# A change to a kernel

A Trainium2 kernel in Tile. Each change is traced through the code before it is run; then its result is given, and at the end why.

## The inputs

From the reference program:

~~~python
D_MODEL = 1024
BATCH = 1
SEQ = 512
DEPTH = 2
CHUNK = 64
Q_BLOCK = 128
N_A = DEPTH // 2
N_B = DEPTH - N_A
NORM_EPS = 1e-6
MLA_HEADS = D_MODEL // 128
MLA_NOPE = 128
MLA_ROPE = 64
MLA_V = 128
MLA_Q_LORA = (3 * D_MODEL) // 4
MLA_KV_LORA = D_MODEL // 2
MLA_THETA = 10000.0
MLA_GATE = MLA_HEADS * MLA_V
MLA_IN = MLA_Q_LORA + MLA_KV_LORA + MLA_ROPE + MLA_GATE
DIFF_HEADS = D_MODEL // 128
DIFF_QK = 64
DIFF_V = 2 * DIFF_QK
DIFF_ROT = DIFF_QK // 4
DIFF_THETA = 500000.0
DIFF_Q_WIDTH = DIFF_HEADS * 2 * DIFF_QK
DIFF_GATE = DIFF_HEADS * DIFF_V
DIFF_IN = DIFF_Q_WIDTH + DIFF_GATE
DIFF_KV = DIFF_HEADS * 2 * DIFF_QK + DIFF_HEADS * DIFF_V
kernel_name = "yoco_mla_diffattn_streaming_hybrid"
_drawn_inputs = setup_inputs
def setup_inputs(seed: int = 0) -> dict:
    key = jax.random.key(seed)
    ks = jax.random.split(key, 24)
    f32 = jnp.float32
    def w(k, shape, fan_in):
        return jax.random.normal(k, shape, f32) * (fan_in ** -0.5)
    def gain(k, shape):
        return 1.0 + 0.02 * jax.random.normal(k, shape, f32)
    x = jax.random.normal(ks[0], (BATCH, SEQ, D_MODEL), f32)
    start = jax.random.randint(ks[1], (BATCH, 1), 0, 4096, dtype=jnp.int32)
    positions = start + jnp.arange(SEQ, dtype=jnp.int32)[None, :]
    return {
        "x": x,
        "positions": positions,
        "a_pre_g": gain(ks[2], (N_A, D_MODEL)),
        "a_w_in": w(ks[3], (N_A, D_MODEL, MLA_IN), D_MODEL),
        "a_q_norm_g": gain(ks[4], (N_A, MLA_Q_LORA)),
        "a_w_uq": w(ks[5], (N_A, MLA_Q_LORA, MLA_HEADS * (MLA_NOPE + MLA_ROPE)), MLA_Q_LORA),
        "a_kv_norm_g": gain(ks[6], (N_A, MLA_KV_LORA)),
        "a_w_uk": w(ks[7], (N_A, MLA_KV_LORA, MLA_HEADS * MLA_NOPE), MLA_KV_LORA),
        "a_w_uv": w(ks[8], (N_A, MLA_KV_LORA, MLA_HEADS * MLA_V), MLA_KV_LORA),
        "a_w_o": w(ks[9], (N_A, MLA_HEADS * MLA_V, D_MODEL), MLA_HEADS * MLA_V),
        "a_post_g": gain(ks[10], (N_A, D_MODEL)),
        "b_kv_norm_g": gain(ks[11], (D_MODEL,)),
        "b_w_kv": w(ks[12], (D_MODEL, DIFF_KV), D_MODEL),
        "b_pre_g": gain(ks[13], (N_B, D_MODEL)),
        "b_w_in": w(ks[14], (N_B, D_MODEL, DIFF_IN), D_MODEL),
        "b_lambda": 0.1 * jax.random.normal(ks[15], (N_B, 4, DIFF_QK), f32),
        "b_subln_g": gain(ks[16], (N_B, DIFF_V)),
        "b_w_o": w(ks[17], (N_B, DIFF_HEADS * DIFF_V, D_MODEL), DIFF_HEADS * DIFF_V),
        "b_post_g": gain(ks[18], (N_B, D_MODEL)),
    }
def setup_inputs(seed=0):
    import zlib
    import numpy as np
    out = dict(_drawn_inputs(seed))
    spreads = {}
    factors = {'a_q_norm_g': 3.175,
     'a_post_g': 2.984,
     'b_kv_norm_g': 3.695,
     'b_pre_g': 3.72,
     'b_subln_g': 4.775,
     'b_post_g': 5.035}
    for name, (base, spread) in spreads.items():
        noise = np.random.default_rng([zlib.crc32(name.encode()), seed]).standard_normal(out[name].shape)
        drawn = base * np.exp(spread * noise) if base else spread * noise
        out[name] = __import__('jax').numpy.asarray(drawn.astype(out[name].dtype))
    for name, factor in factors.items():
        out[name] = (out[name] * factor).astype(out[name].dtype)
    return out
~~~

## The kernel

This version passes the check below. Parts that the changes do not touch are left out, as marked.

~~~python
import math
from contextlib import ExitStack
import numpy as np
import concourse.bacc as bacc
import concourse.bass as bass
import concourse.tile as tile
from concourse import mybir
from concourse.bass_utils import run_bass_kernel_spmd
from concourse.masks import make_identity
F32 = mybir.dt.float32
F32R = mybir.dt.float32r
I32 = mybir.dt.int32
AF = mybir.ActivationFunctionType
ALU = mybir.AluOpType
PSUM = bass.MemoryType.PSUM
DRAM = bass.MemoryType.DRAM
P = 128
S = 512
D = 1024
NT = S // P
KC = D // P
H = 8
EPS = 1e-6
NEG = -1e30
SCALE_A = (128 + 64) ** -0.5
SCALE_B = 64 ** -0.5
LAM_INIT = 0.8 - 0.6 * math.exp(-0.3 * 1)
OFF = [0, 128, 384, 768]
C_PRE, C_Q, C_KV, C_SUB = 0, 8, 14, 18
C_INV, C_SGN, C_ROT, C_REST = 19, 20, 21, 22
C_BKV, C_BPRE, NCOL = 23, 31, 39
SHUF_A = list(range(16, 32)) + list(range(16))
SHUF_B = list(range(8, 16)) + list(range(8)) + list(range(16, 32))
_TP = 2.0 * math.pi
def _short(v, bits):
    m, e = math.frexp(v)
    return math.floor(m * 2 ** bits) * 2.0 ** (e - bits)
PI1 = _short(_TP, 8)
PI2 = _short(_TP - PI1, 8)
PI3 = _short(_TP - PI1 - PI2, 8)
PI4 = _TP - PI1 - PI2 - PI3
WARM = 8
ROUND = 1.5 * 2 ** 23
def f(ap):
    return ap.bitcast(F32)
class Stream:
    def __init__(self, nc, raw, wh, wl):
        self.nc, self.rawp, self.pools = nc, raw, (wh, wl)
        self.units, self.raw, self.done = [], {}, {}
        self.n_load = self.n_split = self.n_get = 0
        self.eng = ("dve", "dve")
        self.first = {}
        self.tailed = set()
        self.cast = False
    def add(self, src, where=None, eng=None):
        self.units.append((src, where or self._tile, eng))
    def _tile(self, which, k):
        tag = ("wh", "wl")[which]
        return self.pools[which].tile([P, 1024], F32R, tag=tag, name=f"{tag}{k}")
    def load(self, upto):
        while self.n_load < min(upto, len(self.units)):
            k = self.n_load
            src = self.units[k][0]
            kc, m = src.shape[1], src.shape[2]
            t = self.first.pop(k) if k in self.first else self.rawp.tile([P, 1024], F32, tag="wr", name=f"wr{k}")
            v = t[:, :kc * m].rearrange("p (k m) -> p k m", k=kc)
            self.nc.sync.dma_start(v, src)
            self.raw[k] = v
            self.n_load += 1
    def split(self, upto):
        self.load(upto)
        while self.n_split < min(upto, len(self.units)):
            k = self.n_split
            to = [self.units[k][1](n, k) for n in range(2)]
            if to[0] is None:
                return
            raw = self.raw.pop(k)
            kc, m = raw.shape[1], raw.shape[2]
            if k in self.tailed:
                hi, lo = (t[:, None, :m + 64] for t in to)
                self.nc.vector.tensor_copy(hi[:, :, :m], raw)
                for a, o in ((0, lo[:, :, :m - 64]), (m - 64, hi[:, :, m:])):
                    v = slice(a, a + o.shape[2])
                    self.nc.vector.tensor_tensor(o, raw[:, :, v], f(hi[:, :, v]), op=ALU.subtract)
            else:
                hi, lo = (t[:, :kc * m].rearrange("p (k m) -> p k m", k=kc) for t in to)
                if self.cast:
                    self.nc.gpsimd.dma_start(hi, self.units[k][0])
                    self.nc.vector.tensor_tensor(lo, raw, f(hi), op=ALU.subtract)
                else:
                    split(self.nc, hi, lo, raw, *(self.units[k][2] or self.eng))
            self.done[k] = (hi, lo)
            self.n_split += 1
    def get(self):
        k = self.n_get
        self.split(k + 1)
        self.n_get += 1
        return self.done.pop(k)
    def ahead(self, n=2):
        self.load(self.n_get + n + 1)
        self.split(self.n_get + n)
def split(nc, hi, lo, src, eng="act", lo_eng="dve"):
    if eng == "act":
        nc.scalar.activation(hi, src, AF.Copy)
    elif eng == "pool":
        nc.gpsimd.tensor_scalar(hi, src, 1.0, 1.0, op0=ALU.mult, op1=ALU.mult)
    else:
        nc.vector.tensor_copy(hi, src)
    (nc.vector if lo_eng == "dve" else nc.gpsimd).tensor_tensor(lo, src, f(hi), op=ALU.subtract)
def body(tc, ins, outs, dbg=None):
    nc = tc.nc
    ctx = ExitStack()
    with ctx:
        _body(ctx, tc, nc, ins, outs, dbg or {})
def _body(ctx, tc, nc, ins, out, dbg):
    pool = lambda name, bufs, **k: ctx.enter_context(tc.tile_pool(name=name, bufs=bufs, **k))
# ... lines 117 to 127 left out
    drp = pool("dr", 1, space=DRAM)
    act, dve, gps, pe = nc.scalar, nc.vector, nc.gpsimd, nc.tensor
    def ps(name):
        return psp.tile([P, 512], F32, tag="ps", name=name)
    def big_t(name, dt=F32R):
        return big.tile([P, 8, 512], dt, tag="big", name=name)
    def hd_t(name, dt=F32R):
        return hd.tile([P, 512], dt, tag="hd", name=name)
    def tmp_t(name, dt=F32):
        return tmp.tile([P, 512], dt, tag="tmp", name=name)
    def tab_t(name):
        return tmp.tile([P, 512], F32, tag="tmp", name=name)
    def sm_t(name, n=4, bufs=None):
        return sm.tile([P, n], F32, tag=name, name=name, bufs=bufs)
    def dump(name, ap):
        if name in dbg:
            nc.sync.dma_start(dbg[name], ap)
    def mm3(o, w, x, first, last):
        pe.matmul(o, w[0], x[0], start=first, stop=False)
        pe.matmul(o, w[0], x[1], start=False, stop=False)
        pe.matmul(o, w[1], x[0], start=False, stop=last)
    cols = const.tile([P, NCOL], F32, name="cols")
# ... lines 150 to 153 left out
    def load_x(a, b):
        for kc in range(a, b):
            nc.sync.dma_start(xr[:, kc], ins["xT"][kc])
    def spare(which, k):
        if which:
            return epool.tile([P, 1280], F32R, tag="e", name=f"sp{k}_{which}")
        return ptp.tile([P, 1280], F32R, tag="pt", name=f"sp{k}_{which}")
    w1 = {}
    def add_wo(src):
        def second(p):
            ws.add(src[1, p], lambda which, k:
                   w1[which][:, 2 * p:2 * p + 2].rearrange("p a b -> p (a b)") if w1 else None)
        for p in range(3):
            ws.add(src[0, p])
            second(p)
        second(3)
        ws.add(src[0, 3])
    ws = Stream(nc, wrp, whp, wlp)
    ws.add(ins["w_g0"][0][:, :, :P])
    ws.add(ins["w_g0"][0][:, :, P:])
    for kc in range(1, KC):
        ws.add(ins["w_g0"][kc], spare if kc in (2, 3) else None)
    ws.tailed = set(range(1, KC + 1))
    for m in range(6):
        ws.add(ins["w_cq"][m])
    for m in range(8):
        ws.add(ins["w_za"][m])
    for n in range(2):
        for p in range(2):
            ws.add(ins["w_uv"][n, p])
    aorder = [("r", 0), ("q", 0), ("k", 0), ("k", 1), ("s", 0), ("q", 1), ("k", 2)]
    for h in range(H):
        aorder.append(("s", h + 1))
        if h + 2 < H and h % 2 == 0:
            aorder.append(("r", h + 2))
        aorder += [("q", h + 2), ("t", h), ("k", h + 3), ("p", h)] if h != 5 else [("t", h), ("q", h + 2), ("p", h)]
    aorder = [(nm, h) for nm, h in aorder if h < H]
    for nm, h in aorder:
        if nm in "rqk":
            ws.add({"r": ins["w_uqr"][h // 2], "q": ins["w_uqn"][h], "k": ins["w_uk"][h]}[nm])
    add_wo(ins["w_oa"])
    for n in range(2):
        for p in range(4):
            ws.add(ins["w_vb"][n, p], spare if n == 0 and p > 1 else None)
    border = [("k", 0), ("q", 0), ("k", 1), ("z", 0), ("s", 0), ("q", 1), ("k", 2), ("z", 1), ("z", 2), ("z", 3)]
    for h in range(H):
        border += [("s", h + 1), ("q", h + 2), ("t", h), ("k", h + 3)]
        border += [("z", z) for z in {1: [4], 3: [5], 5: [6, 7]}.get(h, [])]
        border.append(("p", h))
    border = [(nm, h) for nm, h in border if h < H]
    for nm, h in border:
        if nm in "kqz":
            ws.add(ins[f"w_{nm}b"][h], None, None if nm == "q" else ("pool", "pool"))
    add_wo(ins["w_ob"])
    wraw = big_t("wraw", F32).rearrange("p a b -> p (a b)")
    ws.first = {k: wraw[:, 576 * k - 576:576 * k] for k in range(2, 8)}
    ws.first[0], ws.first[1] = wraw[:, :P], wraw[:, P:576]
    load_x(0, 1)
    nc.sync.dma_start(cols, ins["cols"])
    ws.load(2)
    for kc in range(1, KC):
        load_x(kc, kc + 1)
        ws.load(kc + 2)
    nc.sync.dma_start(posi, bass.AP(ins["pos"].tensor, ins["pos"].offset, [[0, P], [1, S]]))
    ident = const.tile([P, P], F32, name="ident")
    make_identity(nc, ident)
    ones = const.tile([P, P], F32, name="ones")
    dve.memset(ones, 1.0)
    ones_r = const.tile([P, P], F32R, name="ones_r")
    gps.tensor_scalar(ones_r, ones, 1.0, 1.0, op0=ALU.mult, op1=ALU.mult)
    mask = const.tile([P, 512], F32, name="mask")
    gps.memset(mask, 0.0)
    gps.memset(mask[0:64, 448:512], NEG)
    ceps = const.tile([P, 2], F32, name="ceps")
    gps.memset(ceps[:, 0:1], EPS)
    gps.memset(ceps[:, 1:2], math.pi / 2)
    warm = ps("warm")
    for _ in range(WARM):
        pe.matmul(warm[:, :P], ones, ones, start=True, stop=True)
    eps_c, hpi_c = ceps[:, 0:1], ceps[:, 1:2]
    def col(c):
        return cols[:, c:c + 1]
    def rsqrt_rows(r, v2):
        act.activation(r, v2, AF.Ln, scale=2.0)
        act.activation(r, r, AF.Exp, scale=-0.5)
        t = tmp_t("nt")
        act.activation(t, r, AF.Square)
        dve.tensor_tensor(t, t, v2, op=ALU.mult)
        dve.scalar_tensor_tensor(r, t, 1.5, r, op0=ALU.subtract, op1=ALU.mult, reverse0=True)
    def rsqrt_cols(r, v2, n):
        act.activation(r, v2, AF.Ln, scale=2.0)
        act.activation(r, r, AF.Exp, scale=-0.5)
        t = sm_t(f"nt{n}", n)
        dve.tensor_tensor(t, r, r, op=ALU.mult)
        dve.tensor_tensor(t, t, v2, op=ALU.mult)
        dve.scalar_tensor_tensor(r, t, 1.5, r, op0=ALU.subtract, op1=ALU.mult, reverse0=True)
    acc_x = hd_t("acc_x", F32)
    g0 = [ps(f"g0_{m}") for m in range(5)]
    def exp_tables():
        tc.keep_in_program_order(act.preload_act_table_set("natural_log_exp_and_others"))
    def trig():
        tc.keep_in_program_order(act.preload_act_table_set("trig_and_small"))
        C, Sn, ang, n = tab_t("CA"), tab_t("SA"), tmp_t("ang"), tmp_t("n")
        posf = tmp_t("posf")
        dve.tensor_copy(posf, posi)
        dve.tensor_scalar(ang, posf, col(C_INV), None, op0=ALU.mult)
        dve.tensor_scalar(n, ang, 1.0 / _TP, ROUND, op0=ALU.mult, op1=ALU.add)
        dve.tensor_scalar(n, n, ROUND, None, op0=ALU.subtract)
        for part in (PI1, PI2, PI3, PI4):
            dve.scalar_tensor_tensor(ang, n, -part, ang, op0=ALU.mult, op1=ALU.add)
        dve.tensor_scalar(ang, ang, 3.1415925, -3.1415925, op0=ALU.min, op1=ALU.max)
        act.activation(Sn, ang, AF.Sin)
        act.activation(n, ang, AF.Abs)
        act.activation(C, n, AF.Sin, bias=hpi_c, scale=-1.0)
        dve.tensor_scalar(Sn, Sn, col(C_SGN), None, op0=ALU.mult)
        dve.tensor_scalar(C, C, col(C_ROT), col(C_REST), op0=ALU.mult, op1=ALU.add)
        other = []
        for t, name in ((C, "CB"), (Sn, "SB")):
            b = tab_t(name)
            for a in (0, 64):
                act.dma_start(b[a:a + 64], t[64:128])
            act.dma_start(t[64:128], t[0:64])
            other.append(b)
        return C, Sn, *other
    for kc in range(KC):
        for c in first if kc == 0 else [slice(0, 512)]:
            behind = act.activation(xh[:, kc, c], xr[:, kc, c], AF.Copy, scale=col(C_PRE + kc))
        dve.scalar_tensor_tensor(xl[:, kc], xr[:, kc], col(C_PRE + kc), f(xh[:, kc]),
                                 op0=ALU.mult, op1=ALU.subtract)
        g = [ws.get()]
        if kc == 0:
            g.append(ws.get())
        ws.ahead(3 if kc == 0 else 2)
        sq = acc_x if kc == 0 else hd_t("sqx", F32)
        with tc.issue_after(behind.ins):
            act.activation(sq, xr[:, kc], AF.Square)
        if kc:
            gps.tensor_tensor(acc_x, acc_x, sq, op=ALU.add)
        for m in range(5):
            gh, gl = g[1 if kc == 0 and m else 0]
            k = m - 1 if kc == 0 and m else m
            ms = slice(k * P, k * P + P)
            if kc == 0 and m == 0:
                for c in first:
                    pe.matmul(g0[m][:, c], gh[:, 0, ms], xh[:, kc, c], start=c is first[0], stop=False)
                pe.matmul(g0[m], gl[:, 0, ms], xh[:, kc], start=False, stop=False)
                pe.matmul(g0[m], gh[:, 0, ms], xl[:, kc], start=False, stop=False)
                continue
            if m == 4:
                for part in (xh, xl):
                    pe.matmul(g0[m], gh[:, 0, ms], part[:, kc], start=kc == 0 and part is xh, stop=kc == 7 and part is xl)
                continue
            mm3(g0[m], (gh[:, 0, ms], gl[:, 0, ms]), (xh[:, kc], xl[:, kc]), kc == 0, kc == 7)
    ws.cast = True
    def rope(src, C, Sn, shuf):
        a, b = tmp_t("ra"), tmp_t("rb")
        dve.stream_shuffle(b, src, shuf)
        dve.tensor_tensor(a, src, C, op=ALU.mult)
        gps.tensor_tensor(b, b, Sn, op=ALU.mult)
        dve.tensor_tensor(a, a, b, op=ALU.add)
        return a
# ... lines 315 to 321 left out
        wh, wl = ws.get()
        o = ps(f"cq{m}")
        for kc in range(KC):
            mm3(o, (wh[:, kc], wl[:, kc]), (xh[:, kc], xl[:, kc]), kc == 0, kc == KC - 1)
        act.activation(cqh[:, m], o, AF.Copy, scale=col(C_Q + m))
        sq = acc_q if m == 0 else tmp_t("sq")
# ... lines 328 to 337 left out
        sq = acc_kv if m == 0 else hd_t("sqkv", F32)
# ... lines 339 to 348 left out
    pe.matmul(ssx, ones_r, axh, start=True, stop=False)
    pe.matmul(ssx, ones_r, axl, start=False, stop=True)
# ... lines 351 to 356 left out
    pe.matmul(sskv, ones_r, akh, start=True, stop=False)
    pe.matmul(sskv, ones_r, akl, start=False, stop=True)
# ... lines 359 to 368 left out
    zg = big_t("za", F32)
    def za(m):
        wh, wl = ws.get()
        o = ps(f"za{m}")
        for kc in range(KC):
            mm3(o, (wh[:, kc], wl[:, kc]), (xh[:, kc], xl[:, kc]), kc == 0, kc == KC - 1)
        dve.tensor_tensor(zg[:, m], o, rx, op=ALU.mult)
        ws.ahead()
# ... lines 377 to 386 left out
    CA, SA, CB, SB = trig()
# ... lines 388 to 408 left out
    stacks = {}
    qk = {}
    def proj_a(nm, h):
        n, (xa, xb) = (4, (cnh, cnl)) if nm == "k" else (6, (cqh, cql))
        wh, wl = ws.get()
        o = ps(f"{nm}a{h}")
        for kc in range(n):
            mm3(o, (wh[:, kc], wl[:, kc]), (xa[:, kc], xb[:, kc]), kc == 0, kc == n - 1)
        if nm == "r":
            r = rope(o, CA, SA, SHUF_A)
            for g in range(2):
                st = hd_t(f"qs{h + g}")
                hi, lo = st[64 * g:64 * g + 64], st[64 - 64 * g:128 - 64 * g]
                rr = r[64 * g:64 * g + 64]
                act.activation(hi, rr, AF.Copy)
                dve.tensor_tensor(lo, rr, f(hi), op=ALU.subtract)
                stacks[h + g] = st
        else:
            hi, lo = hd_t(f"{nm}nh{h}"), hd_t(f"{nm}nl{h}")
            split(nc, hi, lo, o)
            qk[nm, h] = (hi, lo)
        ws.ahead()
    def softmax_part(h, tags, srcs, nscale):
        e = [epool.tile([P, 1280], F32, tag="e", name=f"e{tag}{h}") for tag in tags]
        st = [[sm_t(n + tag) for n in ("mx", "l", "ri")] for tag in tags]
        for i in range(NT):
            n = P * (i + 1)
            one = slice(i, i + 1)
            for et, (mx, l, _), src in zip(e, st, srcs):
                ev = et[:, OFF[i]:OFF[i] + n]
                o = src(i)
                last = dve.tensor_tensor_reduce(
                    out=ev, in0=o[:, :n], in1=mask[:, 512 - n:], op0=ALU.add, op1=ALU.min, scalar=-3 * NEG,
                    scale=nscale if isinstance(nscale, float) else nscale[:, one], accum_out=mx[:, one])
                act.activation(ev, ev, AF.Exp, bias=mx[:, one], scale=-1.0, accum_out=l[:, one])
        behind[h] = last.ins
        for _, l, ri in st:
            dve.reciprocal(ri, l)
        return [(et, x[2]) for et, x in zip(e, st)]
    behind = {}
    es = {}
    def scores_a(h):
        (qh, ql), (kh, kl) = qk.pop(("q", h)), qk.pop(("k", h))
        st = stacks.pop(h)
        def src(i):
            n = P * (i + 1)
            ti = slice(i * P, i * P + P)
            o = ps(f"sa{h}_{i}")
            mm3(o[:, :n], (qh[:, ti], ql[:, ti]), (kh[:, :n], kl[:, :n]), True, False)
            pe.matmul(o[:, :n], st[:, ti], krh[:, :n], start=False, stop=False)
            pe.matmul(o[:, :n], st[:, ti], krl[:, :n], start=False, stop=True)
            return o
        (e, ri), = softmax_part(h, "a", [src], nsB)
        for i in range(NT):
            ev = e[:, OFF[i]:OFF[i] + P * (i + 1)]
            gps.tensor_scalar(ev, ev, ri[:, i:i + 1], 1.0, op0=ALU.mult, op1=ALU.mult)
        es[h] = e
    PT = [(0, 0), (512, 1), (1024, 2), (896, 3)]
    def transposes(h):
        e = es.pop(h)
        b = [ps(f"pt{h}_{k}") for k in range(3)]
        where = [(b[0], 0), (b[1], 0), (b[2], 0), (b[1], 384)]
        for i in range(NT):
            for j in range(i + 1):
                t, o = where[j]
                pe.transpose(t[:, o + (i - j) * P:o + (i - j) * P + P],
                             e[:, OFF[i] + j * P:OFF[i] + j * P + P], ident)
        ph = ptp.tile([P, 1280], F32R, tag="pt", name=f"pth{h}")
        pl = ptp.tile([P, 1280], F32R, tag="pt", name=f"ptl{h}")
        for k, (o, n) in enumerate(((0, 512), (512, 512), (1024, 256))):
            split(nc, ph[:, o:o + n], pl[:, o:o + n], b[k][:, :n])
        return ph, pl
    def pv(h, p):
        o = ps(f"o{h}")
        hs = slice((h % 4) * P, (h % 4) * P + P)
        for j in range(NT):
            n = 512 - P * j
            off = PT[j][0]
            rhs = (p[0][:, off:off + n], p[1][:, off:off + n])
            v = (vh[:, 2 * j + h // 4, hs], vl[:, 2 * j + h // 4, hs])
            mm3(o[:, P * j:], v, rhs, j == 0, j == NT - 1)
        return o
    def gate_a(h, o):
        dve.tensor_tensor(zg[:, h], o, zg[:, h], op=ALU.mult)
    def split_og(zg, ogh, ogl, hs):
        for h in hs:
            split(nc, ogh[:, h], ogl[:, h], zg[:, h])
    def wo_half0(w, h, tiles):
        ogh, ogl = st["og"]
        for i in tiles:
            ti = slice(i * P, i * P + P)
            mm3(st["acc"][i], (ogh[:, h, ti], ogl[:, h, ti]), (w[0][:, h % 2], w[1][:, h % 2]), h == 0, h == H - 1)
    def wo_half1(o, i, w1, ogh, ogl, hs, c=slice(0, 512)):
        ti = slice(i * P, i * P + P)
        for h in hs:
            mm3(o[:, :c.stop - c.start], (ogh[:, h, ti], ogl[:, h, ti]), (w1[0][:, h, c], w1[1][:, h, c]), h == 0, h == H - 1)
    def rows(src, name, new=lambda n: hd_t(n, F32)):
        t = [new(name + "0"), new(name + "1")]
        for n in range(2):
            nc.sync.dma_start(t[n], src[n])
        return t
    def bcast_row(src, name):
        return rows([bass.AP(src.tensor, src.offset + 512 * n, [[0, P], [1, 512]]) for n in range(2)], name, tab_t)
    half_mean = math.sqrt(0.5 / D)
    def inv_norm(r, halves, junk):
        ss, v2 = sm_t("ss", 3), sm_t("v2", 1)
        for n, o in enumerate(halves):
            act.activation(junk[n], o, AF.Square, scale=half_mean, accum_out=ss[:, n:n + 1])
        for n in range(2, len(halves)):
            dve.tensor_tensor(ss[:, 0:1], ss[:, 0:1], ss[:, n - 1:n], op=ALU.add)
        n = len(halves) - 1
        dve.scalar_tensor_tensor(v2, ss[:, 0:1], 0.5 * EPS, ss[:, n:n + 1], op0=ALU.add, op1=ALU.add)
        rsqrt_cols(r, v2, 1)
    v3 = lambda a: a.rearrange("p (k t) -> p k t", k=4)
    def j3(a, like):
        return v3(a) if len(like.shape) == 3 else a[:, :like.shape[1]]
    def post(parts, done=None):
        r = sm_t("r", 1)
        inv_norm(r, [o for o, _, _, _ in parts], [j3(tmp_t("sq"), o) for o, _, _, _ in parts])
        for o, g, _, t in parts:
            dve.tensor_tensor(t, o, g, op=ALU.mult)
        for n, (_, _, res, t) in enumerate(parts):
            dve.scalar_tensor_tensor(res, t, r, res, op0=ALU.mult, op1=ALU.add)
            if done:
                done(n)
    st = {}
    def wo_pair(q):
        w = ws.get()
        for h in (2 * q, 2 * q + 1):
            wo_half0(w, h, range(NT))
        ws.ahead()
        for _ in range(2 if q == 2 else 1):
            ws.get()
            ws.ahead()
    pe_order = lambda: tc.manual_schedule(engines={mybir.EngineType.PE})
    def wo_end(norm, done, cut=False):
        w = ws.get()
        wo_tile(0, range(2))
        norm(6)
        split_og(zg, *st["og"], [6])
        wo_tile(0, range(2, 5))
        norm(7)
        split_og(zg, *st["og"], [7])
        wo_tile(0, range(5, 7))
        wo_half0(w, 6, range(NT))
        for i in range(NT):
            wo_half0(w, 7, [i])
            if cut and i == NT - 1:
                st["o1", i] = [ps(f"wo1_{i}_{k}")[:, :256] for k in range(2)]
                for o, c in zip(st["o1", i], LAST):
                    wo_half1(o, i, st["w1"], *st["og"], range(H), c)
            else:
                wo_tile(i, range(H) if i else [7])
            if i == 0:
                ws.ahead()
            done(i)
    LAST = [slice(0, 256), slice(256, 512)]
    def wo_tile(i, hs):
        if hs[0] == 0:
            st["o1", i] = ps(f"wo1_{i}")
        wo_half1(st["o1", i], i, st["w1"], *st["og"], hs)
    def attention(order, zg, proj, scores, norm, after):
        pt = {}
        for nm, h in order:
            if nm == "s":
                scores(h)
            elif nm == "t":
                if h == 6:
                    st["og"] = big_t("ogh"), big_t("ogl")
                    with tc.issue_after(behind[6]):
                        split_og(zg, *st["og"], range(5))
                    w1[0], w1[1] = st["w1"] = big_t("w1h"), big_t("w1l")
                    st["acc"] = [ps(f"wo0_{i}") for i in range(NT)]
                    wo_pair(0)
                pt[h] = transposes(h)
                if h == 6:
                    norm(5)
                    split_og(zg, *st["og"], [5])
                    wo_pair(1)
                if h == 7:
                    wo_pair(2)
            elif nm == "p":
                if 0 < h < 6:
                    norm(h - 1)
                after(h, pv(h, pt.pop(h)))
            else:
                proj(nm, h)
    attention(aorder, zg, proj_a, scores_a, lambda h: None, gate_a)
    hT1h, hT1l, hTf = big_t("hT1h"), big_t("hT1l"), big_t("hTf", F32)
    hdr = drp.tile([NT, 2, P, 512], F32, name="hdr")
    hrows = {}
    def chain_a(i, o1):
        res = xrows[i]
        ts = [hTf[:, 4 * n:4 * n + 4, i * P:i * P + P] for n in range(2)]
        post([(v3(o), v3(g), v3(x), t) for o, g, x, t in zip((st["acc"][i], o1), g_a, res, ts)])
        r = sm_t("rh", 1)
        inv_norm(r, [v3(a) for a in res], ts)
        for n in range(2):
            gps.dma_start(hdr[i, n], res[n])
            gps.tensor_scalar(ts[n], v3(res[n]), r, 1.0, op0=ALU.mult, op1=ALU.mult)
        hrows[i] = ts
    gkv_b = cols[:, C_BKV:C_BKV + 8]
    hps = {}
    def trans_h(i):
        hh = hrows.pop(i)
        hps[i] = [ps(f"hT{i}_{n}") for n in range(2)]
        for n, o in enumerate(hps[i]):
            for j in range(4):
                pe.transpose(o[:, j * P:j * P + P], hh[n][:, j], ident)
    def evac_h(i):
        ti = slice(i * P, i * P + P)
        for n, o in enumerate(hps.pop(i)):
            ov = o.rearrange("p (k t) -> p k t", k=4)
            ks = slice(4 * n, 4 * n + 4)
            act.activation(hTf[:, ks, ti], ov, AF.Copy)
            t = tmp_t("hg").rearrange("p (k t) -> p k t", k=4)
            dve.tensor_tensor(t, ov, gkv_b[:, ks].unsqueeze(2).to_broadcast([P, 4, P]), op=ALU.mult)
            split(nc, hT1h[:, ks, ti], hT1l[:, ks, ti], t)
    vb = {}
    def v_evac(i, n, o):
        split(nc, vb["h"][:, 2 * i + n], vb["l"][:, 2 * i + n], o)
    def vb_half0():
# ... lines 631 to 643 left out
    def done_a(i):
        if i == 0:
            w1.clear()
        if i > 1:
            trans_h(i - 2)
        chain_a(i, st["o1", i])
        if i > 1:
            evac_h(i - 2)
        wv.append(ws.get())
        if i < 2:
            ws.ahead()
    g_a = bcast_row(ins["a_post_g"], "ga")
    xrows = [rows([ins["x"][i, n] for n in range(2)], f"xr{i}") for i in range(NT)]
    with pe_order():
        wo_end(lambda h: None, done_a)
        vb_half0()
    vh, vl = vb["h"], vb["l"]
    hT2h, hT2l = big_t("hT2h"), big_t("hT2l")
    lam = tmp_t("lam")[:, :256].rearrange("p (a b) -> p a b", a=4)
    act.dma_start(lam, bass.AP(ins["lam"].tensor, ins["lam"].offset, [[0, P], [64, 4], [1, 64]]))
    lt, ls = tmp_t("lt"), sm_t("ls", 4, 1)
    for k in range(2):
        dve.tensor_tensor(lt[:, 64 * k:64 * k + 64], lam[:, 2 * k], lam[:, 2 * k + 1], op=ALU.mult)
        dve.tensor_reduce(ls[:, k:k + 1], lt[:, 64 * k:64 * k + 64], op=ALU.add, axis=mybir.AxisListType.X)
    act.activation(ls[:, 0:2], ls[:, 0:2], AF.Exp)
    dve.tensor_tensor(ls[:, 2:3], ls[:, 0:1], ls[:, 1:2], op=ALU.subtract)
    dve.tensor_scalar(ls[:, 2:3], ls[:, 2:3], LAM_INIT, None, op0=ALU.add)
    lam_c = ls[:, 2:3]
    dve.tensor_scalar(ls[:, 3:4], col(C_SUB), 1.0 - LAM_INIT, None, op0=ALU.mult)
    gsub = ls[:, 3:4]
    o = [ps(f"vb1_{i}") for i in range(NT)]
    for p in range(4):
        wh, wl = ws.get()
        for kc in (2 * p, 2 * p + 1):
            act.activation(hT2h[:, kc], hTf[:, kc], AF.Copy, scale=col(C_BPRE + kc))
            dve.scalar_tensor_tensor(hT2l[:, kc], hTf[:, kc], col(C_BPRE + kc), f(hT2h[:, kc]),
                                     op0=ALU.mult, op1=ALU.subtract)
        for i in range(NT):
            ti = slice(i * P, i * P + P)
            for j in range(2):
                kc = 2 * p + j
                mm3(o[i], (hT1h[:, kc, ti], hT1l[:, kc, ti]), (wh[:, j], wl[:, j]), kc == 0, kc == KC - 1)
        ws.ahead()
    for i in range(NT):
        v_evac(i, 1, o[i])
    zg = big_t("zb", F32)
    qkb = {}
    def big_proj(h, nm, act_in):
        wh, wl = ws.get()
        o = ps(f"{nm}b{h}")
        for kc in range(KC):
            mm3(o, (wh[:, kc], wl[:, kc]), (act_in[0][:, kc], act_in[1][:, kc]), kc == 0, kc == KC - 1)
        return o
    def proj_b(nm, h):
        act_in = (hT1h, hT1l) if nm == "k" else (hT2h, hT2l)
        r = rope(big_proj(h, nm, act_in), CB, SB, SHUF_B)
        both = [hd_t(f"{nm}{g}") for g in range(2)]
        low = hd_t(f"{nm}l") if nm == "k" else None
        for g, t in enumerate(both):
            own, other = (slice(64 * n, 64 * n + 64) for n in (g, 1 - g))
            act.activation(t[own], r[own], AF.Copy)
            if nm == "q":
                dve.tensor_tensor(t[other], r[own], f(t[own]), op=ALU.subtract)
            else:
                act.activation(t[other], r[own], AF.Copy)
                dve.tensor_tensor(low[own], r[own], f(t[own]), op=ALU.subtract)
        qkb[nm, h] = (both, low)
        ws.ahead()
    def proj_z(h):
        o = big_proj(h, "z", (hT2h, hT2l))
        act.activation(zg[:, h], o, AF.Copy)
        ws.ahead()
    def silu(a, b):
        act.activation(zg[:, a:b], zg[:, a:b], AF.Silu)
        exp_tables()
    def proj_of(nm, h):
        if nm != "z":
            return proj_b(nm, h)
        proj_z(h)
        if h == 3:
            silu(0, 4)
    def scores_b(h):
        (kb, kl), (qb, _) = qkb.pop(("k", h)), qkb.pop(("q", h))
        second = {}
        def src(i):
            n = P * (i + 1)
            ti = slice(i * P, i * P + P)
            os = [ps(f"sb{h}_{g}_{i}") for g in range(2)]
            for g in range(2):
                pe.matmul(os[g][:, :n], qb[g][:, ti], kb[g][:, :n], start=True, stop=False)
            for g in range(2):
                rs = slice(64 * g, 64 * g + 64)
                pe.matmul(os[g][:, :n], qb[g][rs, ti], kl[rs, :n], start=False, stop=True)
            second[i] = os[1]
            return os[0]
        (e1, r1), (e2, r2) = softmax_part(h, "bc", [src, second.get], -SCALE_B)
        dve.tensor_scalar(r2, r2, lam_c, None, op0=ALU.mult)
        for i in range(NT):
            w = slice(OFF[i], OFF[i] + P * (i + 1))
            gps.tensor_scalar(e2[:, w], e2[:, w], r2[:, i:i + 1], 1.0, op0=ALU.mult, op1=ALU.mult)
            dve.scalar_tensor_tensor(e1[:, w], e1[:, w], r1[:, i:i + 1], e2[:, w],
                                     op0=ALU.mult, op1=ALU.subtract)
        es[h] = e1
    ob = {}
    def subln_sq(h, o):
        sq = tmp_t("sqo")
        if h < H - 1:
            s2 = tmp_t("sqo2")
            act.activation(sq[0:64], o[0:64], AF.Square)
            act.activation(s2[0:64], o[64:128], AF.Square)
            dve.tensor_tensor(sq[0:64], sq[0:64], s2[0:64], op=ALU.add)
            ob[h] = tmp_t("sqs", F32R)
            act.activation(ob[h][0:64], sq[0:64], AF.Copy)
            dve.tensor_tensor(ob[h][64:128], sq[0:64], f(ob[h][0:64]), op=ALU.subtract)
        else:
            act.activation(sq, o, AF.Square)
            ob[h] = sq
        dve.scalar_tensor_tensor(zg[:, h], o, gsub, zg[:, h], op0=ALU.mult, op1=ALU.mult)
    def subln(h):
        b = ps(f"ssb{h}")
        pe.matmul(b, ones_r if h < H - 1 else ones, ob.pop(h), start=True, stop=True)
        rs = tmp_t("rs")
        act.activation(rs, b, AF.Ln, bias=eps_c, scale=1.0 / 128)
        act.activation(rs, rs, AF.Exp, scale=-0.5)
        (dve if h > 4 else gps).tensor_tensor(zg[:, h], zg[:, h], rs, op=ALU.mult)
    def after_b(h, o):
        subln_sq(h, o)
        if h in (3, 5):
            silu(h + 1, h + 3)
    attention(border, zg, proj_of, scores_b, subln, after_b)
    def done_b(i):
        if i == NT - 1:
            o = [(0, slice(0, 512), st["acc"][i])] + [(1, c, t) for c, t in zip(LAST, st["o1", i])]
        else:
            o = [(n, slice(0, 512), t) for n, t in enumerate((st["acc"][i], st["o1", i]))]
        og = tmp_t("og0"), tmp_t("og1")
        def store(k):
            n, c, _ = o[k]
            nc.sync.dma_start(out[i, n][:, c], hb[i][n][:, c])
        post([(t, g_b[n][:, c], hb[i][n][:, c], og[n][:, c]) for n, c, t in o], store)
    g_b = bcast_row(ins["b_post_g"], "gb")
    hb = [rows([hdr[i, n] for n in range(2)], f"hr{i}") for i in range(NT)]
    with pe_order():
        wo_end(subln, done_b, True)
_PERM = np.concatenate([np.arange(0, 16), np.arange(32, 48), np.arange(16, 32), np.arange(48, 64)])
def _mt(w):
    k, n = w.shape
    return w.reshape(k // P, P, n // P, P).transpose(2, 1, 0, 3)
def _half(w):
    k = w.shape[0]
    return w.reshape(k // 256, 2, P, 2, 512).transpose(3, 0, 2, 1, 4)
def arrange(inputs):
    a = {k: np.asarray(v) for k, v in inputs.items()}
    x = a["x"][0]
    win, uq, wkv, binw = a["a_w_in"][0], a["a_w_uq"][0], a["b_w_kv"], a["b_w_in"][0]
    kr = win[:, 1280:1344][:, _PERM]
    g0 = np.concatenate([win[:, 768:1280], kr], axis=1)
    uq = uq.reshape(768, H, 192)
    d = {}
    d["xT"] = x.T.reshape(KC, P, S)
    d["x"] = x.reshape(NT, P, 2, 512).transpose(0, 2, 1, 3)
    d["pos"] = a["positions"].reshape(S)
    d["w_g0"] = g0.reshape(KC, P, 1, 576)
    d["w_cq"] = _mt(win[:, :768])
    d["w_za"] = _mt(win[:, 1344:])
    d["w_uqn"] = _mt(uq[:, :, :128].reshape(768, 1024))
    d["w_uqr"] = _mt(uq[:, :, 128:][:, :, _PERM].reshape(768, 512))
    d["w_uk"] = _mt(a["a_w_uk"][0])
    d["w_uv"] = _half(a["a_w_uv"][0])
    d["w_oa"] = _half(a["a_w_o"][0])
    d["w_kb"] = _mt(wkv[:, :1024])
    d["w_vb"] = _half(wkv[:, 1024:])
    d["w_qb"] = _mt(binw[:, :1024])
    d["w_zb"] = _mt(binw[:, 1024:])
    d["w_ob"] = _half(a["b_w_o"][0])
    d["a_post_g"] = a["a_post_g"][0]
    d["b_post_g"] = a["b_post_g"][0]
    d["lam"] = a["b_lambda"][0]
    r = np.arange(P)
    inva = (10000.0 ** (-np.arange(0, 64, 2, dtype=np.float64) / 64)).astype(np.float32)
    invb = (500000.0 ** (-np.arange(0, 16, 2, dtype=np.float64) / 16)).astype(np.float32)
    rot = (r % 64) < 16
    cols = np.zeros((P, NCOL), np.float32)
    for c, g in ((C_PRE, a["a_pre_g"][0]), (C_Q, a["a_q_norm_g"][0]), (C_KV, a["a_kv_norm_g"][0]),
                 (C_SUB, a["b_subln_g"][0]), (C_BKV, a["b_kv_norm_g"]), (C_BPRE, a["b_pre_g"][0])):
        g = g.reshape(-1, P).T
        cols[:, c:c + g.shape[1]] = g
    a_rows = r < 64
    cols[:, C_INV] = np.where(a_rows, inva[((r // 32) % 2) * 16 + r % 16], np.where(rot, invb[r % 8], 0.0))
    cols[:, C_SGN] = np.where(a_rows, np.where(r % 32 < 16, -1.0, 1.0),
                              np.where(rot, np.where(r % 16 < 8, -1.0, 1.0), 0.0))
    cols[:, C_ROT] = a_rows | rot
    cols[:, C_REST] = ~(a_rows | rot)
    d["cols"] = cols
    return {k: np.ascontiguousarray(v) for k, v in d.items()}
def build(nc, d, dbg=None):
    ins = {k: nc.dram_tensor(f"in_{k}", v.shape, mybir.dt.from_np(v.dtype), kind="ExternalInput").ap()
           for k, v in d.items()}
    out = nc.dram_tensor("out", (NT, 2, P, 512), F32, kind="ExternalOutput").ap()
    dd = {k: nc.dram_tensor("dbg_" + k, s, F32, kind="ExternalOutput").ap() for k, s in (dbg or {}).items()}
    with tile.TileContext(nc, schedule_with_timeline_sim=True) as tc:
        body(tc, ins, out, dd)
def kernel(**inputs):
    d = arrange(inputs)
    nc = bacc.Bacc("TRN2", target_bir_lowering=False, num_devices=1)
    build(nc, d)
    r = run_bass_kernel_spmd(nc, [{f"in_{k}": v for k, v in d.items()}], core_ids=[0])
    o = np.asarray(r.results[0]["out"]).reshape(NT, 2, P, 512)
    return np.ascontiguousarray(o.transpose(0, 2, 1, 3)).reshape(1, S, D)
~~~

## The check

Each version is built for the chip and then run in the instruction-level simulator with its race detector on. The run must end, and the outputs must be finite and agree with the reference within bounds. A version can fail by a data race, a semaphore race, a deadlock, NaN or inf, wrong values, a read of memory that it has not written, or a refusal by the build. The simulator fills memory that was never written with NaN and refuses most reads of bytes that still belong to an earlier tile. Tile gives a tile its slot at its first write; tiles of one tag take their slots in the order in which the code first writes them, while other ready work may be reordered; a deadlock over slots is found when the kernel is built.

## Change 1, to the kernel above

~~~diff
--- before.py
+++ after.py
@@ -27,10 +27,9 @@
 LAM_INIT = 0.8 - 0.6 * math.exp(-0.3 * 1)
 OFF = [0, 128, 384, 768]
 C_PRE, C_Q, C_KV, C_SUB = 0, 8, 14, 18
-C_INV, C_SGN, C_ROT, C_REST = 19, 20, 21, 22
-C_BKV, C_BPRE, NCOL = 23, 31, 39
+C_INV, C_SGN = 19, 20
+C_BKV, C_BPRE, NCOL = 21, 29, 37
 SHUF_A = list(range(16, 32)) + list(range(16))
-SHUF_B = list(range(8, 16)) + list(range(8)) + list(range(16, 32))
 _TP = 2.0 * math.pi
 def _short(v, bits):
     m, e = math.frexp(v)
@@ -195,15 +194,11 @@
     for n in range(2):
         for p in range(4):
             ws.add(ins["w_vb"][n, p], spare if n == 0 and p > 1 else None)
-    border = [("k", 0), ("q", 0), ("k", 1), ("z", 0), ("s", 0), ("q", 1), ("k", 2), ("z", 1), ("z", 2), ("z", 3)]
-    for h in range(H):
-        border += [("s", h + 1), ("q", h + 2), ("t", h), ("k", h + 3)]
-        border += [("z", z) for z in {1: [4], 3: [5], 5: [6, 7]}.get(h, [])]
-        border.append(("p", h))
-    border = [(nm, h) for nm, h in border if h < H]
-    for nm, h in border:
-        if nm in "kqz":
-            ws.add(ins[f"w_{nm}b"][h], None, None if nm == "q" else ("pool", "pool"))
+    dense = [("k", m) for m in range(5)] + [("q", m) for m in range(5)]
+    beside = ([("z", m) for m in range(4)] + [("k", m) for m in range(5, 8)] + [("q", m) for m in range(5, 8)]
+              + [("z", m) for m in range(4, 8)])
+    for nm, m in dense + beside:
+        ws.add(ins[f"w_{nm}b"][m])
     add_wo(ins["w_ob"])
     wraw = big_t("wraw", F32).rearrange("p a b -> p (a b)")
     ws.first = {k: wraw[:, 576 * k - 576:576 * k] for k in range(2, 8)}
@@ -266,7 +261,6 @@
         act.activation(n, ang, AF.Abs)
         act.activation(C, n, AF.Sin, bias=hpi_c, scale=-1.0)
         dve.tensor_scalar(Sn, Sn, col(C_SGN), None, op0=ALU.mult)
-        dve.tensor_scalar(C, C, col(C_ROT), col(C_REST), op0=ALU.mult, op1=ALU.add)
         other = []
         for t, name in ((C, "CB"), (Sn, "SB")):
             b = tab_t(name)
@@ -288,7 +282,7 @@
         with tc.issue_after(behind.ins):
             act.activation(sq, xr[:, kc], AF.Square)
         if kc:
-            gps.tensor_tensor(acc_x, acc_x, sq, op=ALU.add)
+            dve.tensor_tensor(acc_x, acc_x, sq, op=ALU.add)
         for m in range(5):
             gh, gl = g[1 if kc == 0 and m else 0]
             k = m - 1 if kc == 0 and m else m
@@ -428,7 +422,7 @@
             split(nc, hi, lo, o)
             qk[nm, h] = (hi, lo)
         ws.ahead()
-    def softmax_part(h, tags, srcs, nscale):
+    def softmax_part(h, tags, srcs, nscale, gap=None):
         e = [epool.tile([P, 1280], F32, tag="e", name=f"e{tag}{h}") for tag in tags]
         st = [[sm_t(n + tag) for n in ("mx", "l", "ri")] for tag in tags]
         for i in range(NT):
@@ -441,6 +435,8 @@
                     out=ev, in0=o[:, :n], in1=mask[:, 512 - n:], op0=ALU.add, op1=ALU.min, scalar=-3 * NEG,
                     scale=nscale if isinstance(nscale, float) else nscale[:, one], accum_out=mx[:, one])
                 act.activation(ev, ev, AF.Exp, bias=mx[:, one], scale=-1.0, accum_out=l[:, one])
+            if gap and i == 1:
+                gap()
         behind[h] = last.ins
         for _, l, ri in st:
             dve.reciprocal(ri, l)
@@ -671,106 +667,154 @@
     lam_c = ls[:, 2:3]
     dve.tensor_scalar(ls[:, 3:4], col(C_SUB), 1.0 - LAM_INIT, None, op0=ALU.mult)
     gsub = ls[:, 3:4]
-    o = [ps(f"vb1_{i}") for i in range(NT)]
-    for p in range(4):
-        wh, wl = ws.get()
-        for kc in (2 * p, 2 * p + 1):
-            act.activation(hT2h[:, kc], hTf[:, kc], AF.Copy, scale=col(C_BPRE + kc))
-            dve.scalar_tensor_tensor(hT2l[:, kc], hTf[:, kc], col(C_BPRE + kc), f(hT2h[:, kc]),
-                                     op0=ALU.mult, op1=ALU.subtract)
+    def vb_half1():
+        o = [ps(f"vb1_{i}") for i in range(NT)]
+        for p in range(4):
+            wh, wl = ws.get()
+            for kc in (2 * p, 2 * p + 1):
+                act.activation(hT2h[:, kc], hTf[:, kc], AF.Copy, scale=col(C_BPRE + kc))
+                dve.scalar_tensor_tensor(hT2l[:, kc], hTf[:, kc], col(C_BPRE + kc), f(hT2h[:, kc]),
+                                         op0=ALU.mult, op1=ALU.subtract)
+            for i in range(NT):
+                ti = slice(i * P, i * P + P)
+                for j in range(2):
+                    kc = 2 * p + j
+                    mm3(o[i], (hT1h[:, kc, ti], hT1l[:, kc, ti]), (wh[:, j], wl[:, j]), kc == 0, kc == KC - 1)
+            ws.ahead()
         for i in range(NT):
-            ti = slice(i * P, i * P + P)
-            for j in range(2):
-                kc = 2 * p + j
-                mm3(o[i], (hT1h[:, kc, ti], hT1l[:, kc, ti]), (wh[:, j], wl[:, j]), kc == 0, kc == KC - 1)
-        ws.ahead()
-    for i in range(NT):
-        v_evac(i, 1, o[i])
+            v_evac(i, 1, o[i])
     zg = big_t("zb", F32)
-    qkb = {}
-    def big_proj(h, nm, act_in):
-        wh, wl = ws.get()
-        o = ps(f"{nm}b{h}")
-        for kc in range(KC):
-            mm3(o, (wh[:, kc], wl[:, kc]), (act_in[0][:, kc], act_in[1][:, kc]), kc == 0, kc == KC - 1)
-        return o
-    def proj_b(nm, h):
-        act_in = (hT1h, hT1l) if nm == "k" else (hT2h, hT2l)
-        r = rope(big_proj(h, nm, act_in), CB, SB, SHUF_B)
-        both = [hd_t(f"{nm}{g}") for g in range(2)]
-        low = hd_t(f"{nm}l") if nm == "k" else None
-        for g, t in enumerate(both):
-            own, other = (slice(64 * n, 64 * n + 64) for n in (g, 1 - g))
-            act.activation(t[own], r[own], AF.Copy)
-            if nm == "q":
-                dve.tensor_tensor(t[other], r[own], f(t[own]), op=ALU.subtract)
-            else:
-                act.activation(t[other], r[own], AF.Copy)
-                dve.tensor_tensor(low[own], r[own], f(t[own]), op=ALU.subtract)
-        qkb[nm, h] = (both, low)
-        ws.ahead()
-    def proj_z(h):
-        o = big_proj(h, "z", (hT2h, hT2l))
-        act.activation(zg[:, h], o, AF.Copy)
-        ws.ahead()
+    rotated = {}
+    scratch = {nm: drp.tile([2 * H, 2, 64, 512], F32, name=f"{nm}dr") for nm in "qk"}
+    def to_scratch(nm, hs, rs, src):
+        parts = hd_t(f"{nm}sh"), hd_t(f"{nm}sl")
+        split(nc, *parts, src)
+        for n, t in enumerate(parts):
+            nc.sync.dma_start(scratch[nm][hs, n, rs], f(t[:]))
+    def rotate(nm, x1, x2):
+        for n, (c, s, op) in enumerate(((x1, x2, ALU.subtract), (x2, x1, ALU.add))):
+            a, b = tmp_t("ra"), tmp_t("rb")
+            dve.tensor_tensor(a, c, CB, op=ALU.mult)
+            dve.tensor_tensor(b, s, SB, op=ALU.mult)
+            dve.tensor_tensor(a, a, b, op=op)
+            to_scratch(nm, slice(0, 2 * H), slice(8 * n, 8 * n + 8), a)
     def silu(a, b):
         act.activation(zg[:, a:b], zg[:, a:b], AF.Silu)
         exp_tables()
-    def proj_of(nm, h):
-        if nm != "z":
-            return proj_b(nm, h)
-        proj_z(h)
-        if h == 3:
-            silu(0, 4)
-    def scores_b(h):
-        (kb, kl), (qb, _) = qkb.pop(("k", h)), qkb.pop(("q", h))
+    def evac(nm, m, o):
+        if nm == "z":
+            act.activation(zg[:, m], o, AF.Copy)
+            if m in (3, 5, 7):
+                silu({3: 0, 5: 4, 7: 6}[m], m + 1)
+        elif m == 0:
+            rotated[nm] = o
+        elif m == 1:
+            rotate(nm, rotated.pop(nm), o)
+        else:
+            g, t = divmod(m - 2, 3)
+            to_scratch(nm, slice(8 * g, 8 * g + 8), slice(16 + 16 * t, 32 + 16 * t), o)
+    def unit(nm, m):
+        x = (hT1h, hT1l) if nm == "k" else (hT2h, hT2l)
+        w = ws.get()
+        o = ps(f"{nm}b{m}")
+        for kc in range(KC):
+            if kc == KC // 2:
+                yield
+            mm3(o, (w[0][:, kc], w[1][:, kc]), (x[0][:, kc], x[1][:, kc]), kc == 0, kc == KC - 1)
+        ws.ahead()
+        evac(nm, m, o)
+        yield
+    halves = (None for nm, m in beside for _ in unit(nm, m))
+    def fill(n):
+        for _ in range(n):
+            next(halves)
+    heads = {}
+    def load_head(h):
+        for g in range(2):
+            q, kh, kl = (hd_t(f"{n}{g}") for n in ("q", "kh", "kl"))
+            nc.sync.dma_start(f(q[:]), scratch["q"][2 * h + g].rearrange("n r t -> (n r) t"))
+            for n, t in enumerate((kh, kl)):
+                nc.sync.dma_start(f(t[:]), scratch["k"][2 * h + g, n].unsqueeze(0).to_broadcast([2, 64, 512]))
+            heads[h, g] = q, kh, kl
+    def scores_b(h, gap):
+        hg = [heads.pop((h, g)) for g in range(2)]
         second = {}
         def src(i):
             n = P * (i + 1)
             ti = slice(i * P, i * P + P)
             os = [ps(f"sb{h}_{g}_{i}") for g in range(2)]
-            for g in range(2):
-                pe.matmul(os[g][:, :n], qb[g][:, ti], kb[g][:, :n], start=True, stop=False)
-            for g in range(2):
-                rs = slice(64 * g, 64 * g + 64)
-                pe.matmul(os[g][:, :n], qb[g][rs, ti], kl[rs, :n], start=False, stop=True)
+            for o, (q, kh, kl) in zip(os, hg):
+                pe.matmul(o[:, :n], q[:, ti], kh[:, :n], start=True, stop=False)
+                pe.matmul(o[:, :n], q[:, ti], kl[:, :n], start=False, stop=True)
             second[i] = os[1]
             return os[0]
-        (e1, r1), (e2, r2) = softmax_part(h, "bc", [src, second.get], -SCALE_B)
+        (e1, r1), (e2, r2) = softmax_part(h, "bc", [src, second.get], -SCALE_B, gap)
         dve.tensor_scalar(r2, r2, lam_c, None, op0=ALU.mult)
         for i in range(NT):
             w = slice(OFF[i], OFF[i] + P * (i + 1))
-            gps.tensor_scalar(e2[:, w], e2[:, w], r2[:, i:i + 1], 1.0, op0=ALU.mult, op1=ALU.mult)
+            act.activation(e2[:, w], e2[:, w], AF.Copy, scale=r2[:, i:i + 1])
             dve.scalar_tensor_tensor(e1[:, w], e1[:, w], r1[:, i:i + 1], e2[:, w],
                                      op0=ALU.mult, op1=ALU.subtract)
         es[h] = e1
     ob = {}
     def subln_sq(h, o):
         sq = tmp_t("sqo")
+        act.activation(sq, o, AF.Square)
         if h < H - 1:
-            s2 = tmp_t("sqo2")
-            act.activation(sq[0:64], o[0:64], AF.Square)
-            act.activation(s2[0:64], o[64:128], AF.Square)
-            dve.tensor_tensor(sq[0:64], sq[0:64], s2[0:64], op=ALU.add)
-            ob[h] = tmp_t("sqs", F32R)
-            act.activation(ob[h][0:64], sq[0:64], AF.Copy)
-            dve.tensor_tensor(ob[h][64:128], sq[0:64], f(ob[h][0:64]), op=ALU.subtract)
+            ob[h] = tmp_t("sqh", F32R), tmp_t("sql", F32R)
+            split(nc, *ob[h], sq)
         else:
-            act.activation(sq, o, AF.Square)
-            ob[h] = sq
+            ob[h] = sq,
         dve.scalar_tensor_tensor(zg[:, h], o, gsub, zg[:, h], op0=ALU.mult, op1=ALU.mult)
     def subln(h):
         b = ps(f"ssb{h}")
-        pe.matmul(b, ones_r if h < H - 1 else ones, ob.pop(h), start=True, stop=True)
+        parts = ob.pop(h)
+        for n, t in enumerate(parts):
+            pe.matmul(b, ones_r if len(parts) > 1 else ones, t, start=n == 0, stop=n == len(parts) - 1)
         rs = tmp_t("rs")
         act.activation(rs, b, AF.Ln, bias=eps_c, scale=1.0 / 128)
         act.activation(rs, rs, AF.Exp, scale=-0.5)
         (dve if h > 4 else gps).tensor_tensor(zg[:, h], zg[:, h], rs, op=ALU.mult)
-    def after_b(h, o):
-        subln_sq(h, o)
-        if h in (3, 5):
-            silu(h + 1, h + 3)
-    attention(border, zg, proj_of, scores_b, subln, after_b)
+    BESIDE = [(1, 1, 2), (1, 2, 2), (1, 2, 1), (1, 0, 1), (1, 1, 1), (1, 0, 1), (0, 0, 0)]
+    def attention_b():
+        pt = {}
+        fill(4)
+        scores_b(0, lambda: fill(1))
+        load_head(1)
+        fill(3)
+        for h in range(H):
+            a, b, c = BESIDE[h] if h + 1 < H else (0, 0, 0)
+            if h + 1 < H:
+                scores_b(h + 1, lambda: fill(a))
+                fill(b)
+            if h + 2 < H:
+                load_head(h + 2)
+            if h == 2:
+                st["og"] = big_t("ogh"), big_t("ogl")
+            if h == 6:
+                w1[0], w1[1] = st["w1"] = big_t("w1h"), big_t("w1l")
+                st["acc"] = [ps(f"wo0_{i}") for i in range(NT)]
+                wo_pair(0)
+            pt[h] = transposes(h)
+            fill(c)
+            if h == 6:
+                subln(5)
+                split_og(zg, *st["og"], [5])
+                wo_pair(1)
+            elif h == 7:
+                wo_pair(2)
+            elif h:
+                subln(h - 1)
+                if h > 1:
+                    split_og(zg, *st["og"], [h - 1] if h > 2 else [0, 1])
+            subln_sq(h, pv(h, pt.pop(h)))
+    with pe_order():
+        vb_half1()
+        for nm, m in dense:
+            for _ in unit(nm, m):
+                pass
+        load_head(0)
+        attention_b()
     def done_b(i):
         if i == NT - 1:
             o = [(0, slice(0, 512), st["acc"][i])] + [(1, c, t) for c, t in zip(LAST, st["o1", i])]
@@ -786,6 +830,11 @@
     with pe_order():
         wo_end(subln, done_b, True)
 _PERM = np.concatenate([np.arange(0, 16), np.arange(32, 48), np.arange(16, 32), np.arange(48, 64)])
+_HALF = 64 * np.arange(2 * H)
+_ROWS_B = np.concatenate(
+    [(_HALF[:, None] + np.arange(8 * n, 8 * n + 8)).ravel() for n in range(2)]
+    + [(_HALF[8 * g:8 * g + 8, None] + np.arange(16 + 16 * t, 32 + 16 * t)).ravel()
+       for g in range(2) for t in range(3)])
 def _mt(w):
     k, n = w.shape
     return w.reshape(k // P, P, n // P, P).transpose(2, 1, 0, 3)
@@ -811,9 +860,9 @@
     d["w_uk"] = _mt(a["a_w_uk"][0])
     d["w_uv"] = _half(a["a_w_uv"][0])
     d["w_oa"] = _half(a["a_w_o"][0])
-    d["w_kb"] = _mt(wkv[:, :1024])
+    d["w_kb"] = _mt(wkv[:, :1024][:, _ROWS_B])
     d["w_vb"] = _half(wkv[:, 1024:])
-    d["w_qb"] = _mt(binw[:, :1024])
+    d["w_qb"] = _mt(binw[:, :1024][:, _ROWS_B])
     d["w_zb"] = _mt(binw[:, 1024:])
     d["w_ob"] = _half(a["b_w_o"][0])
     d["a_post_g"] = a["a_post_g"][0]
@@ -822,18 +871,14 @@
     r = np.arange(P)
     inva = (10000.0 ** (-np.arange(0, 64, 2, dtype=np.float64) / 64)).astype(np.float32)
     invb = (500000.0 ** (-np.arange(0, 16, 2, dtype=np.float64) / 16)).astype(np.float32)
-    rot = (r % 64) < 16
     cols = np.zeros((P, NCOL), np.float32)
     for c, g in ((C_PRE, a["a_pre_g"][0]), (C_Q, a["a_q_norm_g"][0]), (C_KV, a["a_kv_norm_g"][0]),
                  (C_SUB, a["b_subln_g"][0]), (C_BKV, a["b_kv_norm_g"]), (C_BPRE, a["b_pre_g"][0])):
         g = g.reshape(-1, P).T
         cols[:, c:c + g.shape[1]] = g
     a_rows = r < 64
-    cols[:, C_INV] = np.where(a_rows, inva[((r // 32) % 2) * 16 + r % 16], np.where(rot, invb[r % 8], 0.0))
-    cols[:, C_SGN] = np.where(a_rows, np.where(r % 32 < 16, -1.0, 1.0),
-                              np.where(rot, np.where(r % 16 < 8, -1.0, 1.0), 0.0))
-    cols[:, C_ROT] = a_rows | rot
-    cols[:, C_REST] = ~(a_rows | rot)
+    cols[:, C_INV] = np.where(a_rows, inva[((r // 32) % 2) * 16 + r % 16], invb[r % 8])
+    cols[:, C_SGN] = np.where(a_rows & (r % 32 < 16), -1.0, 1.0)
     d["cols"] = cols
     return {k: np.ascontiguousarray(v) for k, v in d.items()}
 def build(nc, d, dbg=None):
~~~

### Trace

**Step 1. Hunks in order.**
1. Constants: `C_ROT`, `C_REST` and `SHUF_B` go; `C_BKV, C_BPRE, NCOL = 21, 29, 37`.
2. Stream: layer B units become `dense` (k0–4, q0–4), then `beside` (14 units).
3. `trig`: the ROT/REST blend of C goes.
4. `acc_x` accumulation moves from gps to DVE.
5. `softmax_part` gains `gap`.
6. `vb_half1` becomes a function. q/k pass through DRAM `scratch` [16,2,64,512]. `rotate`, `to_scratch`, `unit`, `fill`, `load_head` are new; `scores_b`, `subln_sq` and `subln` change; `attention_b` runs under `pe_order`. Tags: big, hd, tmp, e, pt, ps.
7. Host: `_ROWS_B` permutes `w_kb` and `w_qb`; INV and SGN change.

**Step 2. Columns and tables.** C_SUB is 18, INV 19, SGN 20, BKV 21–28, BPRE 29–36, and NCOL is 37: no overlap. For rows below 64, ROT was 1 and REST 0, so removing the blend leaves CA alone. CB and SB copy `t[64:128]` to both halves. Those rows hold `invb[r % 8]` with sign +1, and 64 is a multiple of 8, so row 8·hh+j carries frequency j.

**Step 3. Permutation and rotation.** Are the right 128 rows in each unit? `_ROWS_B` first lists, for n=0, rows 0–7 of each of 16 half-heads, then rows 8–15. That fills tiles 0 and 1. Then for g=0, t=0..2, it lists rows 16+16t..31+16t of half-heads 0–7 (tiles 2, 3, 4), and for g=1 tiles 5, 6, 7. The total is 256+768=1024. `divmod(m - 2, 3)` gives m=2 → (0,0), m=4 → (0,2), m=7 → (1,2), which agrees. `rotate` forms x1·C−x2·S into rows 0–7 and x2·C+x1·S into rows 8–15, the same as the removed signed shuffle. Each DVE product has one PSUM operand (`c` or `s`) and one SBUF table, within the Trainium skill's one-PSUM-input rule for VectorE.

**Step 4. Scratch coverage.** Rows 0–15 come from tiles 0 and 1 for all 16 half-heads, and rows 16–63 from three tiles per group, in both hi and lo. Head 0 needs g=0, whose last unit is q4; `load_head(0)` follows `dense`. Head 4 needs m=5..7 and is loaded at h=2.

**Step 5. Fill counts.** 14 units give 28 yields. Before the loop: 4+1+3=8, so z0–z3 are done and `silu(0,4)` is issued. h=0 adds 4 (12: k5, k6). h=1 adds 5 (17: k7, q5, half of q6). h=2 adds a+b=3 (20: q6, q7), then `load_head(4)`. Thus every write for group 1 is coded before its read. c=1 gives 21; h=3 gives 23, h=4 26, h=5 28. No `next` is exhausted. z5 finishes at 24, in the gap at h=4, before `subln_sq(4)`; z7 finishes at 28, before `subln_sq(6)`. Every gate is written, and passed through silu, in time.

**Step 6. Weight stream.** `unit` calls `ws.get()` in dense-then-beside order, as the adds do. A unit suspended at its half does not get a second weight. `add_wo` then meets `wo_pair`: 1+1, 1+1, 1+2, and one in `wo_end`: eight units, all consumed. While `w1` is empty `second` returns None and `split` returns; h=6 sets `w1` before `wo_pair(0)`.

**Step 7. Big slots under fixed PE order.** Does allocating `og` as early as h=2 overfill the tag? The pool sizes are left out, so live sets are compared with the old ones. `vb_half1` holds hT1 (2), hTf, hT2 (2), vb (2): 7, as before. hTf dies and zb follows: 7. `og` is first written in iteration 2, after 20 halves: k7 ended at 14, so both hT1 tiles are dead: 7 again. `w1` is written at h=6, after z7 ended at 28 and freed hT2: 7. The printed old code also reached 7. No growth.

**Step 8. hd, tmp and e slots.** `load_head(h+2)` follows `scores_b(h+1)`, so at most two heads (12 tiles) are requested, and the second can wait for matmuls earlier in PE order. `to_scratch` tiles free after DMA stores that depend on no later PE work. tmp holds CB and SB only until `rotate("q")`; `ob` now has two tiles per head instead of one, after those are dead. For e, scores(h+1) before transposes(h) needs eb(h), eb(h+1), ec(h+1): three. The old order also coded three, but PE work there could be reordered. With two slots the fixed order would stall; the bufs line is left out, so this stays open.

**Step 9. PSUM.** Live tiles needing later PE work in `dense` and `attention_b`: `rotated` o (one, until unit 1), a half-open unit (one), and `acc` from h=6 (four). At h=6 there are acc 4 + transposes 3 + ssb 1 = 8, and the transposes' evacuation needs no later PE work. The half-open unit is gone by then. It closes. Accumulation groups stay in one ps tile each, so a gap unit does not clear a score's bits.

**Step 10. Scores.** q holds hi in rows 0–63 and lo in 64–127; kh and kl are repeated over both halves. The two K=128 matmuls give (qh+ql)·(kh+kl). `start=True`, then `stop=True`, on each o. Correct.

**Step 11. DMA operands.** `scratch[nm][hs, n, rs]` is [16,8,512] or [8,16,512] against [128,512], and the k load is [2,64,512] against [128,512]. Element counts agree (65536), the SBUF side has partitions in dim 0 only, and the split dims are on the DRAM side. Would the builder demand equal shapes? The Trainium skill does not say; printed older DMAs all have equal shapes. Both sides are bitcast to F32, so no cast on an SP queue arises; the skill makes float32r destinations cast, GpSimd only. The bytes were already rounded by `split`. Whether the builder tracks the producer dtype of an F32R operand is unknown. The DRAM store-then-load order comes from the dr tile, as `hdr` does; the names `qdr` and `kdr` differ.

**Step 12. Normalisation and output.** `subln` sums sqh and sql through `ones_r` with start on the first, stop on the last; head 7 uses one fp32 `ones`. At h=2 `split_og` takes [0,1], after subln(0) and subln(1); then h−1 up to 4, and 5 at h=6. `wo_pair(0)` uses 0 and 1, `(1)` 2 and 3, `(2)` 4 and 5; `wo_end` splits 6 and 7. All are written before being read.

**Step 13. Small edits.** ACT Copy with `scale=r2[:, i:i+1]` is a [P,1] pointer scale, legal on ScalarE. The `acc_x` add on DVE has two SBUF inputs of the same start partition.

**Step 14. Weighing.** No arithmetic, coverage or order fault was found. The riskiest access is the DRAM scratch read for head 4, closed by the count of 20 halves before `load_head(h + 2)` at h=2. Residual risks are a builder refusal of the unequal DMA shapes or the F32-written F32R tiles, and a slot stall on e under fixed PE order. The forecast is a pass.

Verdict before the run: it passes the check (chance of passing: 71 in 100).

### Result

The version passed the check. It also gave the right result on a Trainium2 chip.

## Why change 1 passed

A near version produced NaN or inf:

~~~text
NonfiniteError: qdr_2922 has 16384 nan elements, 25%
~~~

From that version to this one:

~~~diff
--- before.py
+++ after.py
@@ -750,6 +750,4 @@
             return os[0]
         (e1, r1), (e2, r2) = softmax_part(h, "bc", [src, second.get], -SCALE_B, gap)
-        if h + 1 < H:
-            load_head(h + 1)
         dve.tensor_scalar(r2, r2, lam_c, None, op0=ALU.mult)
         for i in range(NT):
@@ -783,4 +781,5 @@
         fill(4)
         scores_b(0, lambda: fill(1))
+        load_head(1)
         fill(3)
         for h in range(H):
@@ -789,4 +788,6 @@
                 scores_b(h + 1, lambda: fill(a))
                 fill(b)
+            if h + 2 < H:
+                load_head(h + 2)
             if h == 2:
                 st["og"] = big_t("ogh"), big_t("ogl")
~~~

The place most likely to break is the DRAM read in `load_head(4)`. It reads `scratch["q"][8]` and `[9]`, which are complete only once q5, q6 and q7 have passed `to_scratch`. The code decides the rule: a scratch row must be written, in program order, before the load that reads it. Tile can only order a read behind writes already issued.

Each `beside` unit takes two `fill` steps, so q6 ends at 18 and q7 at 20. Before h = 2, 17 steps are done. The gap in `scores_b(3)` gives 18 and `fill(b)` with b = 2 gives 20. `load_head(h + 2)` stands after `fill(b)`.

The near version called `load_head(h + 1)` inside `scores_b`, after `softmax_part` but before `fill(b)`. In `scores_b(3)` that was at 18, so q7 was missing. q7 writes rows 48 to 63 of half-heads 8 to 15. One half-head lacks 2 × 16 × 512 = 16384 elements of 2 × 64 × 512 = 65536, which is 25%, exactly as the message says for `qdr`. The message does not name the load; the head 4 load is inferred from this count. K was complete at 14.

The trace in hindsight. Steps 4, 5 and 14 decided it: 20 halves before `load_head(h + 2)` at h = 2. The recount gives 8, 12, 17, 20, 21, 23, 26, 28, as stated, and that margin has no slack.

Step 7 is false in a detail: "first written in iteration 2, after 20 halves". `big_t` is called at 20, but `split_og` writes first after `fill(c)`, at 21. The conclusion stands, since k7 ended at 14. Step 8 says that `ob` has two tiles per head; head 7 keeps one (`ob[h] = sq,`). Step 11 says that both sides are bitcast to F32; only the SBUF side is, through `f(t[:])`, while `scratch` is declared F32. Neither slip changes its step's conclusion.

Steps 7, 8 and 9 rested on the left-out pool lines, and step 7 also on the partly left-out `vb` allocation. The pass settles step 8's doubt about e slots and step 11's about unequal DMA shapes, for these shapes, and about a refusal of these F32R tiles, filled from `scratch` through F32 views. The chip's right result is given separately.

To carry over. When a kernel interleaves producer units with loads from a DRAM scratch tile, count the producer steps done at each load call, including where inside the called function it stands, against the last unit that fills the rows read.
